# A change to a kernel

A Trainium2 kernel in raw Bass. Each change is traced through the code before it is run; then its result is given, and at the end why.

## The inputs

From the reference program:

~~~python
D_MODEL = 1024
BATCH = 1
SEQ = 1024
DEPTH = 1
DEC_BATCH = 8
DEC_SEQ = 4
PAST_LEN = 2048
PAGE_SIZE = 128
RWKV_HEAD_DIM = 64
RWKV_HEADS = D_MODEL // RWKV_HEAD_DIM
RWKV_WIDTH = RWKV_HEADS * RWKV_HEAD_DIM
DECAY_LORA = 64
AAA_LORA = 64
GATE_LORA = 128
LNX_EPS = 64e-5
RWKV_COLS = 3 * RWKV_WIDTH + DECAY_LORA + AAA_LORA + GATE_LORA
ATTN_HEAD_DIM = 64
HEADS_PER_GROUP = 4
WINDOWS = (128, 512, 2048)
DILATIONS = (1, 4, 16)
N_GROUPS = len(WINDOWS)
ATTN_WIDTH = N_GROUPS * HEADS_PER_GROUP * ATTN_HEAD_DIM
ATTN_OUT_WIDTH = HEADS_PER_GROUP * ATTN_HEAD_DIM
ATTN_SCALE = ATTN_HEAD_DIM ** -0.5
BLOCK = 128
NEG = -1e30
D_FF = 4 * D_MODEL
PLE_DIM = 256
NORM_EPS = 1e-6
IN_COLS = RWKV_COLS + 3 * ATTN_WIDTH + 2 * D_MODEL
kernel_name = "rwkv7_dilated_swa_hybrid_step"
~~~

The reference program's inputs, by name, type and shape:

~~~text
x_prompt: float32 [1, 1024, 1024]
x_sample: float32 [8, 4, 1024]
cache_kv_g0: float32 [1, 8, 128, 2, 4, 64]
cache_kv_g1: float32 [1, 8, 512, 2, 4, 64]
cache_kv_g2: float32 [1, 8, 2048, 2, 4, 64]
state_wkv: float32 [1, 8, 16, 64, 64]
state_shift: float32 [1, 8, 3328]
p_prompt: float32 [1, 1, 1024, 256]
p_sample: float32 [1, 8, 4, 256]
norm_mix: float32 [1, 1024]
w_in: float32 [1, 1024, 7680]
shift_mu: float32 [1, 3328]
decay_w0: float32 [1, 1024]
decay_w2: float32 [1, 64, 1024]
aaa_a0: float32 [1, 1024]
aaa_a2: float32 [1, 64, 1024]
gate_g2: float32 [1, 128, 1024]
k_k: float32 [1, 1024]
k_a: float32 [1, 1024]
r_k: float32 [1, 16, 64]
lnx_w: float32 [1, 1024]
lnx_b: float32 [1, 1024]
w_branch_rwkv: float32 [1, 1024, 1024]
w_branch_attn: float32 [1, 256, 1024]
w_out: float32 [1, 1024, 1024]
norm_mlp: float32 [1, 1024]
w_ff1: float32 [1, 1024, 4096]
w_ff2: float32 [1, 4096, 1024]
norm_ple: float32 [1, 1024]
w_ple: float32 [1, 256, 1024]
w_ple_gate: float32 [1, 1024, 1024]
norm_final: float32 [1024]
~~~

## The kernel

This version passes the check below. Parts that the changes do not touch are left out, as marked.

~~~python
import concourse.bass as bass
from concourse import mybir
from contextlib import ExitStack
F32 = mybir.dt.float32
F32R = mybir.dt.float32r
ACT = mybir.ActivationFunctionType
ALU = mybir.AluOpType
AXX = mybir.AxisListType.X
P = 128
D = 1024
KT = D // P
SEQ = 1024
DB, DS = 8, 4
NS = DB * DS
T = SEQ + NS
NT = 3
TT = T // NT
HD = 64
PAIRS = 8
RT = 26
GROUPS, HPG = 3, 4
DIL = (1, 4, 16)
STEP = (1, 4, 8)
AW = HPG * HD
BL = 128
NB = SEQ // BL
C = 64
QC = 4
QUADS = SEQ // (C * QC)
QT = QC * C
# ... lines 31 to 33 left out
LEVELS = 6
SLEVELS = 2
FFQ = 8
FFT = 4 * KT // FFQ
# ... lines 38 to 69 left out
    def done(self, name, ins):
        assert self.names[self.at % len(self.names)] == name, (name, self.names[self.at % len(self.names)])
        self.at += 1
        ins.then_inc(self.sem, 1)
    def wait(self, eng, name, turn):
        eng.wait_ge(self.sem, turn * len(self.names) + ((self.first + self.ahead) * len(self.names) + self.names.index(name) + 1))
# ... lines 76 to 103 left out
class RmsNorm:
    def __init__(self, nc, name, x, gain, cst, out, psum, ctx, top, low=None):
        sb = lambda n, *s: ctx.enter_context(nc.sbuf_tensor(f"{name}_{n}", [P, *s], F32))
        sem = lambda n: top.enter_context(nc.semaphore(f"{name}_{n}"))
# ... lines 108 to 113 left out
    def ready(self, eng, k):
        eng.wait_ge(self.normed if self.low is None else self.low_done, k + 1)
# ... lines 116 to 136 left out
    def scalar_high(self, act):
        for k in range(KT):
            act.wait_ge(self.normed, k + 1)
            self.nc.scalar.activation(self.out[:, k, :], self.full[:, k % 2, :], ACT.Copy).then_inc(self.high_done, 1)
# ... lines 141 to 184 left out
def attention_projection(nc, top, g, hT, wa, wb, wa_in, wb_in, tables_in, psum, qT, kT, vtok, vnew, k_out, v_out, prefetch):
    with ExitStack() as ctx:
        sem = lambda n: top.enter_context(nc.semaphore(f"{n}{g}"))
        full, evac, v_full, v_evac, stored = (sem(n) for n in ("qk_full", "qk_evac", "v_full", "v_evac", "kv_stored"))
        with nc.Block() as block:
# ... lines 190 to 224 left out
            def _(act):
                for i in range(4):
                    act.wait_ge(full, i + 1)
                    dst = (qT if i < 2 else kT)[:, i % 2, :]
                    nc.scalar.activation(thirds(dst), psum[:, 3 * (i % 2):3 * (i % 2) + 3, 0:TT], ACT.Copy, scale=HD ** -0.5 if i < 2 else 1.0).then_inc(evac, 1)
# ... lines 230 to 235 left out
def prompt_counts(nc, top):
    sem = lambda n: top.enter_context(nc.semaphore(f"att_{n}"))
    names = {"pool": ["q0", "q1"], "score": ["scores"], "pe": ["pt", "pv"], "vec": ["mask", "max"], "out": ["o"], "act": ["e0", "e1", "e2", "e3", "pt"]}
    return [Steps(sem(n), names[n], ahead=2) for n in names], sem("zero"), [sem(f"stored{s}") for s in range(2)]
def attention_prompt(nc, top, g, counts, psum, qT, kT, vtok, att, ident, scratch, prefetch):
    with ExitStack() as ctx:
        sb = lambda n, *s: ctx.enter_context(nc.sbuf_tensor(f"{n}{g}", [P, *s], F32))
# ... lines 243 to 247 left out
        (pool_s, score_s, pe_s, vec_s, out_s, act_s), zero, stored = counts
# ... lines 249 to 287 left out
        with nc.Block() as block:
            @block.gpsimd
            def _(pool):
                if g == 0:
                    pool_s.begin(pool)
                pool.wait_ge(zero, g + 1)
# ... lines 294 to 310 left out
            def _(pe):
# ... lines 312 to 315 left out
                def scores(t, f, both, s, k):
# ... lines 317 to 319 left out
                    for h in range(HPG):
                        if g == 0:
                            keys = dilated(kT[:, h // 2, 0:SEQ], 0, f - 1 if both else f, nk)
                        elif g == 1:
                            keys = dilated(kT[:, h // 2, 0:SEQ], 1, f, nk, 0)
                        else:
                            keys = dilated(kT[:, h // 2, 0:SEQ], 2, f, nk)
# ... lines 327 to 346 left out
            def _(vec):
# ... lines 348 to 351 left out
                nc.vector.memset(qz[:, :, :, :, :], 0.0).then_inc(zero, 1)
# ... lines 353 to 361 left out
                def values(t, f, both, s, k):
                    pe_s.wait(vec, "pv", t)
                    out_s.done("o", nc.vector.tensor_copy(stage[:, s, 0:AW], O))
# ... lines 365 to 396 left out
def sample_scores(nc, top, g, psum, qT, kT, att, K, k_in, scores):
    tt = 1 if g == 0 else DS
    with ExitStack() as ctx:
        Q = ctx.enter_context(nc.sbuf_tensor(f"sq{g}", [P, 2, NS, 32], F32))
        sem = lambda n: top.enter_context(nc.semaphore(f"samp_{n}{g}"))
        k_new, q_up, full, done = (sem(n) for n in ("k_new", "q_up", "full", "done"))
# ... lines 403 to 426 left out
def sample_attention(nc, top, ctx, psum, att, ident, scores, vnew, V, v_in, v2_in, attn):
    sb = lambda n, s: ctx.enter_context(nc.sbuf_tensor(n, s, F32))
# ... lines 429 to 432 left out
    sem = lambda n: top.enter_context(nc.semaphore(f"sa_{n}"))
# ... lines 434 to 450 left out
    def placing(act):
        act.wait_ge(summed, 1)
        for hp in range(2):
            for h in range(2):
                rows = slice(h * HD, (h + 1) * HD)
                src = psum[rows, 2 + hp, 0:P].rearrange("p (n h) -> p h n", h=HPG)[:, 2 * hp + h, :]
                nc.scalar.activation(attn[rows, hp, SEQ:T], src, ACT.Copy).then_inc(placed, 1)
# ... lines 458 to 485 left out
def attention_ends(nc, top, psum, ident, scratch, attn, prefetch, samples):
    with ExitStack() as ctx:
        sb = lambda n, *s: ctx.enter_context(nc.sbuf_tensor(n, [P, NB, *s], F32))
        rows = sb("cg_rows", GROUPS, STG)
        w, wd, nmin, den = sb("cg_w", GROUPS, HPG), sb("cg_wd", GROUPS, HPG), sb("cg_min", HPG), sb("cg_den", HPG)
        sem = lambda n: top.enter_context(nc.semaphore(f"cg_{n}"))
        loaded, chain, exped, summed, turned, placed = (sem(n) for n in ("loaded", "chain", "exped", "summed", "turned", "placed"))
        sample_vector, sample_scalar, sample_placing, sample_tensor, sample_last = samples(ctx)
        with nc.Block() as block:
# ... lines 495 to 500 left out
            def _(vec):
# ... lines 502 to 518 left out
                for n in range(NB):
                    vals = rows[:, n, :, 0:AW].rearrange("p g (h e) -> p g h e", h=HPG)
                    nc.vector.tensor_tensor(vals, vals, w[:, n, :, :][:, :, :, None].to_broadcast([P, GROUPS, HPG, HD]), ALU.mult).then_inc(chain, 1)
# ... lines 522 to 526 left out
            def _(act):
# ... lines 528 to 530 left out
                for n in range(NB):
                    act.wait_ge(turned, n + 1)
                    nc.scalar.activation(attn[:, :, n * BL:(n + 1) * BL], psum[:, 4 + n % 2, 0:2 * BL].rearrange("p (a t) -> p a t", a=2), ACT.Copy).then_inc(placed, 1)
# ... lines 534 to 545 left out
def rwkv_lora_inputs(nc, top, hT, w_lora, shift0, vec_sb, mu1, cst, psum, low, shift_sb):
    with ExitStack() as ctx:
        sb = lambda n, s: ctx.enter_context(nc.sbuf_tensor(n, s, F32))
        w = sb("lora_w", [P, KT, 2 * P])
        raw = sb("lora_raw", [P, 2, 1 + T])
        part = sb("lora_part", [P, 2, T])
        sem = lambda n: top.enter_context(nc.semaphore(n))
        loaded, full, evac, lerp, kept, zero, done = (sem(f"lora_{n}") for n in ("loaded", "full", "evac", "lerp", "kept", "zero", "done"))
        with nc.Block() as block:
# ... lines 555 to 563 left out
            def _(act):
                for i in range(2):
                    acc = psum[:, 3 * i:3 * i + 3, 0:TT]
                    act.wait_ge(full, i + 1)
                    nc.scalar.activation(thirds(raw[:, i, 1:1 + T]), acc, ACT.Copy).then_inc(evac, 1)
                    nc.scalar.activation(thirds(part[:, i, :]), acc, ACT.Copy, scale=mu1[:, 24 + i:25 + i]).then_inc(evac, 1)
                act.wait_ge(lerp, 2)
                nc.scalar.activation(low[0:HD, 0, :], low[0:HD, 0, :], ACT.Tanh).then_inc(done, 1)
# ... lines 572 to 574 left out
            def _(pool):
                for i in range(2):
                    pool.wait_ge(evac, 2 * i + 1)
                    nc.gpsimd.tensor_copy(shift_sb[:, 24 + i, 0:1], raw[:, i, SEQ:SEQ + 1]).then_inc(kept, 1)
                    nc.gpsimd.tensor_copy(shift_sb[:, 24 + i, 1:9], raw[:, i, SEQ + DS:1 + T:DS]).then_inc(kept, 1)
            @block.vector
            def _(vec):
                nc.vector.memset(raw[:, :, 0:1], 0.0).then_inc(zero, 1)
                vec.wait_ge(zero, 1)
                for i in range(2):
                    mu = vec_sb[:, VEC["shift_mu"] + 24 + i:VEC["shift_mu"] + 25 + i]
                    vec.wait_ge(evac, 2 * i + 2)
                    nc.vector.scalar_tensor_tensor(low[:, i, :], raw[:, i, 0:T], mu, part[:, i, :], ALU.mult, ALU.add).then_inc(lerp, 1)
                    vec.wait_ge(lerp, 2 * i + 1)
                    nc.vector.scalar_tensor_tensor(low[:, i, SEQ:T:DS], shift0[:, 24 + i, :], mu, part[:, i, SEQ:T:DS], ALU.mult, ALU.add).then_inc(lerp, 1)
def rwkv_pairs(nc, top, hT, w_pair, shift0, s0T, vec_sb, mu1, ka1, cst, psum, low, shift_sb, out, wkv_p, wkv_s):
    with ExitStack() as ctx:
        sb = lambda n, *s: ctx.enter_context(nc.sbuf_tensor(n, [P, *s], F32))
        w3, lora_w, gate_w = sb("rkv_w", KT, 3 * P), sb("lora2_w", P), sb("gate_w", P)
        raws = [sb(f"raw_{z}", 1 + T) for z in "rkv"]
        bonus, rinv, norm, centred, bias = sb("bonus", T), sb("rinv", T), sb("norm", T), sb("centred", T), sb("bias", 2)
        zr, zk, zv, sg, cs, pp, pr, av, kkn = (sb(n, T) for n in ("zr", "zk", "zv", "sg", "cs", "pp", "pr", "av", "kkn"))
        mixed = (zr, zk, zv)
        H0, second = [sb("H0", QC, P), sb("H1", QC, P)], centred[:, 0:2 * QC * P].rearrange("p (h c t) -> p h c t", h=2, c=QC)
# ... lines 599 to 611 stand in the diff
        level = cst("level").rearrange("p (l c) -> p l c", l=LEVELS)
        tok8 = cst("tok8")
        half = (slice(0, HD), slice(HD, P))
        accA, accB = psum[:, 0:3, :], psum[:, 3:6, :]
        bank = lambda i: psum[:, i, :]
        G = [bank(0).rearrange("p (c t) -> p c t", c=QC), bank(1).rearrange("p (c t) -> p c t", c=QC)]
# ... lines 618 to 620 left out
        inv = [m.rearrange("p (c t) -> p c t", c=QC) for m in (bank(4)[:, 0:QT], bank(4)[:, QT:2 * QT], bank(5)[:, 0:QT])]
        side = lambda i: bank(6 + i % 2)[:, 0:TT]
        ahead = [bank(6)[:, 0:TQ], bank(7)[:, 0:TQ], bank(6)[:, 0:TQ]]
        RH, UU, SS = inv
        def steps(name, names, ahead=1):
            return Steps(top.enter_context(nc.semaphore(name)), names, ahead)
        zero = top.enter_context(nc.semaphore("rwkv_zero"))
# ... lines 628 to 630 left out
        pe_n = steps("pe_next", ["r", "k", "v"])
        act_n = steps("act_next", ["r", "k", "v"])
        tri = lambda n: [f"{n}{i}" for i in range(NT)]
        pe_p = steps("pe_pair", [*tri("decay"), *tri("aaa"), *tri("ksum")])
        act_p = steps("act_pair", ["bias_w", "bias_a", "part_k", "part_r", *tri("sig_w"), "part_v", *tri("sig_a"), "ksq", "t1", "ln", "rn", "pp", "pr", "pi"])
        vec_p = steps("vec_pair", ["lerp_k", "cum", "before", *tri("nmax"), "lerp_r", "lerp_v", "s_zero0", "s_zero1", "kkn", "bb", "kmod"])
# ... lines 637 to 657 stand in the diff
        vec_o = steps("vec_post", ["rkk", *tri("bon"), "yc", "yn", "yb", "out"])
        act_o = steps("act_post", ["sq", "ln", "rs"])
        all_steps = {"pe": [pe_n, pe_g, pe_p, pe_q, pe_s, pe_o], "act": [act_n, act_p, act_q, act_s, act_o], "vec": [vec_p, vec_h, vec_q, vec_s, vec_o], "pool": [pool_p, pool_q, pool_s]}
# ... lines 661 to 666 left out
        with nc.Block() as block:
            @block.sync
            def _(sp):
# ... lines 670 to 673 left out
                def pair(j):
                    pe_o.wait(sp, "gate", j - 1)
                    sp.dma_start(gate_w[:, :], w_pair[bass.ds(j, 1), :, 3 * KT * P + P:WPAIR].rearrange("o p c -> p (o c)")).then_inc(gw_in, 16)
                    vec_s.wait(sp, "s1", j - 1)
                    pe_s.wait(sp, "y", j - 1)
                    for h in range(2):
                        sp.dma_start(SVs[half[h], h, :, :], s0T[bass.ds(j, 1), half[h], :, :].rearrange("o p b v -> p (o b) v")).then_inc(s0_in, 16)
                    if not isinstance(j, int) or j < PAIRS - 1:
                        pe_p.wait(sp, "aaa2", j)
                        lora(j + 1)
                    if not isinstance(j, int):
                        pe_n.wait(sp, "v", (j + 1) * QUADS + (QUADS - 1))
                        rkv(j + 2)
                    vec_q.wait(sp, f"s1{QC - 1}", j * QUADS + (QUADS - 1))
                    for h in range(2):
                        sp.dma_start(wkv_p[bass.ds(j, 1), half[h], :].rearrange("o p v -> p (o v)"), SV[half[h], 0, h, :]).then_inc(sp_out, 16)
                    vec_s.wait(sp, "dec", j)
                    sp.dma_start(wkv_s[bass.ds(j, 1), :, :, :].rearrange("o p b v -> p (o b) v"), Rx[:, :, :]).then_inc(ss_out, 16)
                rkv(0)
# ... lines 693 to 699 stand in the diff
                sp.wait_ge(sp_out, 32 * PAIRS)
                sp.wait_ge(ss_out, 16 * PAIRS)
            @block.gpsimd
            def _(pool):
                for s in all_steps["pool"]:
                    s.begin(pool)
                def ahead_of(j):
                    for n, z in ((1, "k"), (0, "r"), (2, "v")):
                        raw = raws[n]
                        act_n.wait(pool, "v", j * QUADS + (QUADS - 1))
                        pool_p.done(f"keep_{z}", nc.gpsimd.tensor_copy(shift_sb[:, bass.ds(j + n * KT, 1), 0:1].rearrange("p a b -> p (a b)"), raw[:, SEQ:SEQ + 1]))
                        pool_p.done(f"keep8_{z}", nc.gpsimd.tensor_copy(shift_sb[:, bass.ds(j + n * KT, 1), 1:9].rearrange("p a b -> p (a b)"), raw[:, SEQ + DS:1 + T:DS]))
                        act_p.wait(pool, f"part_{z}", j)
# ... lines 713 to 719 stand in the diff
                        pe_q.wait(pool, "tk", n - 1)
                        pe_s.wait(pool, "tk", j - 1)
                        pool_q.done("b", nc.gpsimd.tensor_tensor(BK[:, :, 0:3:2, :], quad_cols(av, q)[:, :, None, :].to_broadcast([P, QC, 2, C]), quad_cols(cs, q)[:, :, None, :].to_broadcast([P, QC, 2, C]), ALU.mult))
                        pool_q.done("k", nc.gpsimd.tensor_tensor(BK[:, :, 1, :], quad_cols(zk, q), quad_cols(cs, q), ALU.mult))
                    tail = slice(SEQ, T)
                    pe_q.wait(pool, "tk", j * QUADS + (QUADS - 1))
                    pool_s.done("b", nc.gpsimd.tensor_tensor(BK[:, 0, 0:3:2, 0:NS], av[:, None, tail].to_broadcast([P, 2, NS]), cs[:, None, tail].to_broadcast([P, 2, NS]), ALU.mult))
                    pool_s.done("k", nc.gpsimd.tensor_tensor(BK[:, 0, 1, 0:NS], zk[:, tail], cs[:, tail], ALU.mult))
# ... lines 728 to 734 stand in the diff
            def _(act):
                for s in all_steps["act"]:
                    s.begin(act)
# ... lines 738 to 744 stand in the diff
                    def part(n, z):
                        act_p.done(f"part_{z}", nc.scalar.activation(mixed[n][:, :], raws[n][:, 1:1 + T], ACT.Copy, scale=mu1[:, bass.ds(j + n * KT, 1)]))
                    act_n.wait(act, "v", j * QUADS + (QUADS - 1))
# ... lines 748 to 750 left out
                    act_p.done("bias_w", nc.scalar.activation(bias[:, 0:1], col("decay_w0", j), ACT.Copy))
# ... lines 752 to 783 left out
                def pair(j, more):
                    piece = ahead_of(j + 1) if more else iter(())
                    def keys(st, pe_t, n, c):
                        pe_t.wait(act, "tk", n)
                        st.done("kb", nc.scalar.activation(KB[:, c, :, :], TK[:, c, :, :], ACT.Copy))
                    def values(st, pe_t, n, c, samples):
                        pe_t.wait(act, "vt", n)
                        if samples:
                            for h in range(2):
                                o = half[1 - h]
                                st.done(f"sv{h}", nc.scalar.activation(SVs[o, h, :, :], VT[o, 0, :][:, None, :].to_broadcast([HD, DB, HD]), ACT.Copy))
                            for h in range(2):
                                st.done(f"v{h}", nc.scalar.activation(UV[half[1 - h], 0, h, :], VT[half[1 - h], 0, :], ACT.Copy))
                        else:
# ... lines 798 to 818 stand in the diff
                            vec_p.wait(act, "lerp_v", j)
                            pe_q.wait(act, f"y{QC - 1}", n - 1)
                            pe_s.wait(act, "y", j - 1)
# ... lines 822 to 828 stand in the diff
                                if c:
                                    vec_q.wait(act, f"s1{c - 1}", n)
                                else:
                                    vec_q.wait(act, f"s1{QC - 1}", n - 1)
# ... lines 833 to 836 left out
                                pe_q.wait(act, f"u{c}", n)
                                act_q.done(f"u1_{c}", nc.scalar.activation(UV[HD:P, c, 1, :], UU[HD:P, c, :], ACT.Copy))
                                if more and c == 1:
                                    evacuate(1, (j + 1) * QUADS + q, q)
                            pe_q.wait(act, f"y{QC - 1}", n)
                            act_q.done("y", nc.scalar.activation(quad_cols(kkn, q), Y[:, :, :], ACT.Copy))
                            if more:
                                evacuate(2, (j + 1) * QUADS + q, q)
                    nq = j * QUADS + (QUADS - 1)
                    pe_q.wait(act, f"y{QC - 1}", nq)
# ... lines 847 to 853 stand in the diff
                    pe_s.wait(act, "y", j)
                    act_s.done("y", nc.scalar.activation(kkn[:, SEQ:T], Y[:, 0, 0:NS], ACT.Copy))
                    next(piece, None)
# ... lines 857 to 859 left out
                    act_o.done("ln", nc.scalar.activation(thirds(rinv[:, :]), accA[:, :, 0:TT], ACT.Ln, scale=1.0 / HD, bias=cst("lnx_eps")))
                    act_o.wait(act, "ln", j)
# ... lines 862 to 881 stand in the diff
                        st.done(f"m{h}", nc.vector.tensor_tensor(Hs[h][o, c, :], G[h][o, c, :], bc(m[o, :]), ALU.mult))
                def mask_rb(st, c, m, bc):
                    for h in range(2):
                        st.done(f"rb{h}", nc.vector.tensor_tensor(RB[half[h], c, h, :], G[h][half[h], c, C:P], bc(m[half[h], C:P]), ALU.mult))
                def doubling(st, pe_t, act_t, n, c, levels, bc, fill=lambda: None):
                    pe_t.wait(vec, "G0", n)
                    st.done("g0", nc.vector.tensor_tensor(Gs[:, c, :], inv[0][:, c, :], bc(level[:, 0, :]), ALU.mult))
                    st.wait(vec, "g0", n)
# ... lines 890 to 892 left out
                    st.wait(vec, "xa1", n)
                    st.done("xt0", nc.vector.tensor_tensor(XT[:, c, :], XT[:, c, :], bc(ident2), ALU.add))
                    fill()
                    for i in range(1, levels):
                        pe_t.wait(vec, f"G{i}", n)
                        st.done(f"g{i}", nc.vector.tensor_tensor(Gs[:, c, :], inv[0][:, c, :], bc(level[:, i, :]), ALU.mult))
                        if i < levels - 1:
                            pe_t.wait(vec, f"W{i}", n)
                            st.done(f"x{i}", nc.vector.tensor_tensor(X[:, c, :], inv[1][:, c, :], X[:, c, :], ALU.add))
                        pe_t.wait(vec, f"WT{i}", n)
# ... lines 903 to 905 left out
                def ahead_of(j):
# ... lines 907 to 917 left out
                    vec_p.done("before", nc.vector.tensor_tensor(pp[:, :], cs[:, :], sg[:, :], ALU.subtract))
# ... lines 919 to 926 left out
                    pe_q.wait(vec, f"y{QC - 1}", j * QUADS - 1)
# ... lines 928 to 938 left out
                def pair(j, more):
                    piece = ahead_of(j + 1) if more else iter(())
                    over = lambda m: m[:, None, :].to_broadcast([m.shape[0], QC, m.shape[1]])
                    every = slice(0, QC)
                    def operands(q):
# ... lines 944 to 950 left out
                        act_q.wait(vec, f"sp1{QC - 1}", n - 2)
                        vec_q.wait(vec, f"s1{QC - 1}", n - 2)
# ... lines 953 to 962 left out
                    for q in range(QUADS):
# ... lines 964 to 966 left out
                        pe_q.wait(vec, f"y{QC - 1}", n - 1)
                        vec_q.wait(vec, f"s1{QC - 1}", n - 1)
# ... lines 969 to 975 left out
                        for c in range(QC):
                            pe_q.wait(vec, f"rhs{c}", n)
                            vec_q.done(f"rhs{c}", nc.vector.tensor_copy(rhs[:, c, :], RH[:, c, :]))
                            pe_q.wait(vec, f"u{c}", n)
                            vec_q.done(f"u0{c}", nc.vector.tensor_copy(UV[0:HD, c, 0, :], UU[0:HD, c, :]))
                            pe_q.wait(vec, f"s{c}", n)
                            act_q.wait(vec, f"sp1{c}", n)
# ... lines 983 to 991 left out
                    pe_q.wait(vec, f"y{QC - 1}", j * QUADS + (QUADS - 1))
# ... lines 993 to 1031 left out
                    vec_o.done("yb", nc.vector.scalar_tensor_tensor(bonus[:, :], rinv[:, :], col("lnx_b", j), bonus[:, :], ALU.add, ALU.add))
                    vec_o.wait(vec, "yb", j)
                    pe_o.wait(vec, "gate", j)
# ... lines 1035 to 1048 stand in the diff
                        for k in range(KT):
                            mm = nc.tensor.matmul(ahead[z], w3[:, k, z * P:(z + 1) * P], hT[:, k, bass.ds(q * TQ, TQ)], start=k == 0, stop=k == KT - 1)
                            if k == KT - 1:
                                pe_n.done("rkv"[z], mm)
                            yield
# ... lines 1054 to 1061 stand in the diff
                            yield
                def token_major(st, n, chunks, act_t):
                    for c in chunks:
                        for h in range(2):
                            last = nc.tensor.matmul(TK[:, c, h, :], BK[:, c, h:h + 2, :], ident[:, half[h]], start=True, stop=True)
                    st.done("tk", last)
                    yield
                    act_t.wait(pe, "vs", n)
                    for c in chunks:
                        for h in range(2):
# ... lines 1072 to 1077 stand in the diff
                    for i in range(levels):
# ... lines 1079 to 1085 stand in the diff
                        if i == 0:
                            after_first()
                            fill(FILL["G0"])
# ... lines 1089 to 1105 stand in the diff
                    pe.wait_ge(lw_in, 16 * j + 16)
                    for n in range(NT):
                        if n < 2:
                            vec_o.wait(pe, f"bon{1 + n}", j - 1)
                            act_n.wait(pe, "v", j * QUADS + (QUADS - 1))
# ... lines 1111 to 1123 left out
                def pair(j, more):
                    piece = ahead_of(j + 1) if more else iter(())
# ... lines 1126 to 1131 left out
                    for q in range(QUADS):
# ... lines 1133 to 1135 left out
                        def fill(count):
                            for _ in range(count):
                                next(product_ahead, None)
                        inverse(pe_q, n, range(QC), vec_q, act_q, LEVELS, fill, vec_h)
                        fill(FILL["inverse"])
                        act_q.wait(pe, "v1", n)
                        vec_h.wait(pe, "m1", n)
                        act_q.wait(pe, "y", n - 1)
                        for c in range(QC):
                            if c:
                                vec_q.wait(pe, f"s1{c - 1}", n)
                            elif q:
                                vec_q.wait(pe, f"s1{QC - 1}", n - 1)
                            else:
                                vec_p.wait(pe, "s_zero1", j)
                            for h in range(2):
                                mm = nc.tensor.matmul(RH[half[h], c, :], Hs[h][:, c, 0:C], SV[:, c, h, :], start=True, stop=True)
                            pe_q.done(f"rhs{c}", mm)
# ... lines 1154 to 1163 stand in the diff
                            vec_q.wait(pe, f"u0{c}", n)
                            act_q.wait(pe, f"u1_{c}", n)
                            for h in range(2):
                                mm = nc.tensor.matmul(SS[half[h], c, :], KB[:, c, h, :], UV[:, c, h, :], start=True, stop=True)
                            pe_q.done(f"s{c}", mm)
# ... lines 1169 to 1174 left out
                    act_q.wait(pe, "y", nq)
                    vec_q.wait(pe, f"s1{QC - 1}", nq)
                    nothing = lambda count: None
                    vec_o.wait(pe, "rkk", j)
                    if more:
                        act_n.wait(pe, "v", (j + 1) * QUADS + (QUADS - 1))
# ... lines 1181 to 1186 left out
                    for _ in grams(pe_s, j, range(1), H[0], vec_s, pool_s):
                        pass
                    next(piece, None)
# ... lines 1190 to 1203 stand in the diff
                    pe_s.done("s", mm)
                    for h in range(2):
                        nc.tensor.matmul(Y[half[h], 0, 0:NS], UV[:, 0, h, :], RB[:, 0, h, 0:NS], start=True, stop=False)
                        for b in range(DB):
                            mm = nc.tensor.matmul(Y[half[h], 0, DS * b:DS * b + DS], SVs[:, h, b, :], H[0][h][:, 0, C + DS * b:C + DS * b + DS], start=False, stop=b == DB - 1)
# ... lines 1209 to 1219 left out
                    for n in range(NT):
                        mm = nc.tensor.matmul(accB[:, n, 0:TT], gate_w[:, :], low[:, 1, cols(n)], start=True, stop=True)
# ... lines 1222 to 1228 stand in the diff
    return nc.scalar.activation(parts[0][:, s, :], raw[:, s, 0:KT * P], ACT.Copy)
def split_low(nc, raw, parts, s):
    return nc.gpsimd.tensor_tensor(parts[1][:, s, :], raw[:, s, 0:KT * P], parts[0][:, s, :].bitcast(F32), ALU.subtract)
def gated_stage(nc, top, name, w_src, width, tiles, psum, x, out, add, low=None, norm=None):
    nb = len(tiles)
    with ExitStack() as ctx:
        sb = lambda n, *s: ctx.enter_context(nc.sbuf_tensor(f"{name}_{n}", [P, *s], F32))
# ... lines 1236 to 1243 left out
        w_in = [top.enter_context(nc.semaphore(f"{name}_w_in{s}")) for s in range(2)]
        pe_s = Steps(top.enter_context(nc.semaphore(f"{name}_pe")), [f"{m}{i}" for i in range(nb) for m in ("gate", "branch")], ahead=2)
        act_s = Steps(top.enter_context(nc.semaphore(f"{name}_act")), [f"gate{i}" for i in range(nb)] + (["high"] if low is not None else []), ahead=2)
        vec_s = Steps(top.enter_context(nc.semaphore(f"{name}_vec")), [f"mul{i}" for i in range(nb)] + [f"add{i}" for i in range(nb - 1 + add)] + (["low"] if low is not None else []), ahead=2)
# ... lines 1248 to 1343 left out
def residual_projection(nc, top, name, w_src, psum, src, x, x_src):
    with ExitStack() as ctx:
        raw = ctx.enter_context(nc.sbuf_tensor(f"{name}_raw", [P, 2, KT * P], F32))
        parts = [ctx.enter_context(nc.sbuf_tensor(f"{name}_{n}", [P, 2, KT * P], F32R)) for n in ("high", "low")]
        acc = [psum[:, 0:3, :], psum[:, 3:6, :]]
        w_in = [top.enter_context(nc.semaphore(f"{name}_w_in{s}")) for s in range(2)]
        pe_s = Steps(top.enter_context(nc.semaphore(f"{name}_pe")), ["full"], ahead=2)
        act_s = Steps(top.enter_context(nc.semaphore(f"{name}_act")), ["high"], ahead=2)
        pool_s = Steps(top.enter_context(nc.semaphore(f"{name}_pool")), ["low"], ahead=2)
        vec_s = Steps(top.enter_context(nc.semaphore(f"{name}_vec")), ["add"], ahead=2)
        x_in = top.enter_context(nc.semaphore(f"{name}_x_in"))
        with nc.Block() as block:
            @block.sync
            def _(sp):
                with sp.Fori(0, KT // 2) as i:
                    for s in range(2):
                        pool_s.wait(sp, "low", 2 * i + s - 2)
                        sp.dma_start(raw[:, s, :], w_src[bass.ds(2 * i + s, 1), :, :].rearrange("o p c -> p (o c)")).then_inc(w_in[s], 16)
# ... lines 1362 to 1396 left out
def mlp(nc, top, w_src, psum, h, ff, x, norm):
    with ExitStack() as ctx:
        raw = ctx.enter_context(nc.sbuf_tensor("ff_raw", [P, 2, KT * P], F32))
# ... lines 1400 to 1402 left out
        w_in = [top.enter_context(nc.semaphore(f"ff_w_in{s}")) for s in range(2)]
        ups, downs, chunks = range(FFT), range(KT), range(2 * FFT)
        pe_s = Steps(top.enter_context(nc.semaphore("ff_pe")), [f"up{c}" for c in ups] + [f"down{m}" for m in downs])
        high_s = Steps(top.enter_context(nc.semaphore("ff_w_high_done")), [f"high{c}" for c in chunks])
        pool_s = Steps(top.enter_context(nc.semaphore("ff_w_low_done")), [f"low{c}" for c in chunks])
        act_s = Steps(top.enter_context(nc.semaphore("ff_act")), [f"{n}{c}" for c in ups for n in ("relu", "square", "high")])
        vec_s = Steps(top.enter_context(nc.semaphore("ff_vec")), [f"low{c}" for c in ups] + [f"add{m}" for m in downs])
# ... lines 1410 to 1412 left out
        with nc.Block() as block:
            @block.sync
            def _(sp):
                with sp.Fori(0, FFQ) as q:
                    for c in chunks:
                        before, turn = chunk(c - 2, q)
                        pool_s.wait(sp, f"low{before}", turn)
                        sp.dma_start(raw[:, c % 2, :], w_src[bass.ds(2 * FFT * q + c, 1), :, :].rearrange("o p c -> p (o c)")).then_inc(w_in[c % 2], 16)
# ... lines 1421 to 1491 left out
def program(nc, ins, outs):
    with ExitStack() as ctx:
        sb = lambda n, s: ctx.enter_context(nc.sbuf_tensor(n, s, F32))
# ... lines 1495 to 1505 left out
        sem = lambda n: ctx.enter_context(nc.semaphore(n))
        cst = lambda n: cst_sb[:, CST[n][0]:CST[n][1]]
        gain = lambda n: vec_sb[:, VEC[n]:VEC[n] + KT]
        with nc.sbuf_tensor("x_in", [P, KT, T], F32) as x_in:
# ... lines 1510 to 1519 left out
        with ExitStack() as c1:
# ... lines 1521 to 1525 left out
            V = [sb1(f"sample_v{g}", [P, DB, 1 if g == 0 else DS, AW]) for g in range(GROUPS - 1)]
# ... lines 1527 to 1533 left out
            with ExitStack() as c2:
# ... lines 1535 to 1541 left out
                for g in range(GROUPS):
# ... lines 1543 to 1545 left out
                    values = [(V[g][:, :, :, :], ins[f"vc{g}"], v_in)] if g < GROUPS - 1 else []
# ... lines 1547 to 1576 left out
        with nc.sbuf_tensor("y", [P, KT, T], F32) as y:
# ... lines 1578 to 1618 left out
def _layout(np, a):
# ... lines 1620 to 1626 left out
    q0, k0, v0, g0 = rw, rw + 3 * AW, rw + 6 * AW, rw + 9 * AW
    heads = lambda c: [w_in[:, c + AW * g:c + AW * (g + 1)] for g in range(GROUPS)]
# ... lines 1629 to 1658 left out
def _results(np, r):
    y = r["yT"].transpose(2, 1, 0).reshape(T, D)
    kv_p, kv_s = [], []
    for g, keep in enumerate((128, 512, SEQ)):
# ... lines 1663 to 1670 left out
        vs = r["v_new"][:, g].reshape(DB, DS, HPG, HD)
# ... lines 1672 to 1677 left out
def kernel(**inputs):
# ... lines 1679 to 1683 left out
    ins = {k[3:]: nc.dram_tensor(k, v.shape, F32, kind="ExternalInput").ap() for k, v in arrays.items()}
# ... lines 1685 to 1689 left out
~~~

## The check

Each version is built for the chip and then run in the instruction-level simulator with its race detector on. The run must end, and the outputs must be finite and agree with the reference within bounds. A version can fail by a data race, a semaphore race, a deadlock, NaN or inf, wrong values, a read of memory that it has not written, or a refusal by the build. The simulator fills memory that was never written with NaN and refuses most reads of bytes that still belong to an earlier tile.

## Change 1, to the kernel above

~~~diff
--- before.py
+++ after.py
@@ -599,13 +599,13 @@
         H = [[m[:, :, :] for m in H0], [second[:, h, :, :] for h in range(2)]]
         BK = sb("BK", QC, 3, C)
         KB = sb("KB", QC, 2, C)
-        LT = sb("LT", QC, P)
+        LT = sb("LT", QC, C)
         RB = sb("RB", QC, 2, C)
-        Gs, Gd, X, XT, XTd = sb("Gs", QC, C), sb("Gd", QC, P), sb("X", QC, C), sb("XT", QC, C), sb("XTd", QC, P)
+        Gs, X, XT, SP = sb("Gs", QC, C), sb("X", QC, C), sb("XT", QC, C), sb("SP", C)
         SU = sb("SU", QC, 2, 2, C)
         SV, UV = SU[:, :, 0, :, :], SU[:, :, 1, :, :]
         rhs, PC = sb("rhs", QC, C), sb("PC", 2, QC)
-        Vs, SP = rhs, Gs[:, 0, :]
+        Vs = rhs
         SVs, UVx, Rx = sb("SVs", 2, DB, HD), sb("UVx", 2, DB, HD), sb("Rx", DB, HD)
         ident, ident2 = cst("ident"), cst("ident2")
         ones2, gram, gram_s, reset = cst("ones2"), cst("gram"), cst("gram_s"), cst("reset")
@@ -637,21 +637,20 @@
         pool_p = steps("pool_pair", [f"{m}_{z}" for z in "krv" for m in ("keep", "keep8", "first")])
         inv_pe = lambda levels: ["G0", "tk"] + [m if m == "vt" else f"{m}{i}" for i in range(1, levels) for m in (("G", "vt", "W", "WT") if i == 1 else ("G", "W", "WT")) if not (m == "W" and i == levels - 1)]
         inv_vec = lambda levels: ["g0", "x0", "xa0", "xa1", "xt0"] + [f"{m}{i}" for i in range(1, levels) for m in ("g", "x", "xt") if not (m == "x" and i == levels - 1)]
-        inv_act = lambda levels, v: ["xd0_0", "xd1_0", "kb"] + [f"{m}_{i}" for i in range(1, 2) for m in ("gd0", "gd1", "xd0", "xd1")] + v + [f"{m}_{i}" for i in range(2, levels) for m in ("gd0", "gd1", "xd0", "xd1")]
         pe_g = steps("pe_gram", ["gram0", "gram1"])
         vec_h = steps("vec_first", ["r0", "r1", "a0", "a1", "pc", "l0", "l1", "m0", "m1"])
         pe_q = steps("pe_quad", [*inv_pe(LEVELS), *[f"{m}{c}" for c in range(QC) for m in ("rhs", "u", "s", "y")]])
         vec_q = steps("vec_quad", ["rb0", "rb1",
                                    *inv_vec(LEVELS),
                                    *[f"{m}{c}" for c in range(QC) for m in ("rhs", "u0", "s0", "s1")]], ahead=2)
-        act_q = steps("act_quad", ["vs", *inv_act(LEVELS, ["v0", "v1"]),
+        act_q = steps("act_quad", ["vs", "kb", "v0", "v1",
                                    *[f"{m}{c}" for c in range(QC) for m in ("sp0", "sp1", "u1_")], "y"], ahead=2)
         pool_q = steps("pool_quad", ["b", "k"])
         pe_s = steps("pe_samp", ["gram0", "gram1", *inv_pe(SLEVELS), "rhs", "u", "s", "y"])
         vec_s = steps("vec_samp", ["r0", "r1", "a0", "a1", "l0", "l1", "m0", "m1", "rb0", "rb1",
                                    *inv_vec(SLEVELS),
                                    "sel", "rhs", "u0", "ux0", "ux1", "s0", "s1", "dec"])
-        act_s = steps("act_samp", ["vs", *inv_act(SLEVELS, ["sv0", "sv1", "v0", "v1"]),
+        act_s = steps("act_samp", ["vs", "kb", "sv0", "sv1", "v0", "v1",
                                    "u1", "y"])
         pool_s = steps("pool_samp", ["b", "k"])
         pe_o = steps("pe_post", [*tri("bonus"), "mean", "var", "gate"])
@@ -678,10 +677,10 @@
                     pe_s.wait(sp, "y", j - 1)
                     for h in range(2):
                         sp.dma_start(SVs[half[h], h, :, :], s0T[bass.ds(j, 1), half[h], :, :].rearrange("o p b v -> p (o b) v")).then_inc(s0_in, 16)
-                    if not isinstance(j, int) or j < PAIRS - 1:
+                    if j < PAIRS - 1:
                         pe_p.wait(sp, "aaa2", j)
                         lora(j + 1)
-                    if not isinstance(j, int):
+                    if j < PAIRS - 2:
                         pe_n.wait(sp, "v", (j + 1) * QUADS + (QUADS - 1))
                         rkv(j + 2)
                     vec_q.wait(sp, f"s1{QC - 1}", j * QUADS + (QUADS - 1))
@@ -693,7 +692,7 @@
                 lora(0)
                 pe_n.wait(sp, "v", QUADS - 1)
                 rkv(1)
-                with sp.Fori(0, PAIRS - 2) as j:
+                for j in range(0, PAIRS - 2):
                     pair(j)
                 for j in (PAIRS - 2, PAIRS - 1):
                     pair(j)
@@ -713,7 +712,7 @@
                         pool_p.wait(pool, f"keep8_{z}", j)
                         pool_p.done(f"first_{z}", nc.gpsimd.tensor_copy(raw[:, SEQ:T:DS], shift0[:, bass.ds(j + n * KT, 1), :].rearrange("p a b -> p (a b)")))
                 def pair(j, more):
-                    with pool.Fori(0, QUADS) as q:
+                    for q in range(0, QUADS):
                         n = j * QUADS + q
                         act_p.wait(pool, "pi", j)
                         vec_p.wait(pool, "kmod", j)
@@ -728,7 +727,7 @@
                     if more:
                         ahead_of(j + 1)
                 ahead_of(0)
-                with pool.Fori(0, PAIRS - 1) as j:
+                for j in range(0, PAIRS - 1):
                     pair(j, True)
                 pair(PAIRS - 1, False)
             @block.scalar
@@ -738,7 +737,7 @@
                 def evacuate(i, m, q):
                     pe_n.wait(act, "rkv"[i], m)
                     act_n.done("rkv"[i], nc.scalar.activation(raws[i][:, bass.ds(q * TQ + 1, TQ)], ahead[i], ACT.Copy))
-                with act.Fori(0, QUADS) as q:
+                for q in range(0, QUADS):
                     for i in range(3):
                         evacuate(i, q, q)
                 def ahead_of(j):
@@ -798,21 +797,7 @@
                             for h in range(2):
                                 o = half[1 - h]
                                 st.done(f"v{h}", nc.scalar.activation(SU[o, :, :, h, :], VT[o, :, None, :].to_broadcast([HD, QC, 2, HD]), ACT.Copy))
-                    def diagonals(st, pe_t, vec_t, n, c, levels, samples, fill=lambda: None):
-                        for i in range(levels):
-                            if i:
-                                vec_t.wait(act, f"g{i}", n)
-                                for h in range(2):
-                                    st.done(f"gd{h}_{i}", nc.scalar.activation(Gd[half[h], c, h * C:(h + 1) * C], Gs[half[h], c, :], ACT.Copy))
-                            vec_t.wait(act, f"xt{i}", n)
-                            for h in range(2):
-                                st.done(f"xd{h}_{i}", nc.scalar.activation(XTd[half[h], c, h * C:(h + 1) * C], XT[half[h], c, :], ACT.Copy))
-                            if i == 0:
-                                keys(st, pe_t, n, c)
-                                fill()
-                            if i == 1:
-                                values(st, pe_t, n, c, samples)
-                    with act.Fori(0, QUADS // 2) as i:
+                    for i in range(0, QUADS // 2):
                         for s in range(2):
                             q = 2 * i + s
                             n = j * QUADS + q
@@ -822,7 +807,8 @@
                             act_q.done("vs", nc.scalar.activation(Vs[:, :, :], quad_cols(zv, q), ACT.Copy))
                             pe_q.wait(act, f"y{QC - 1}", n - 1)
                             pe_s.wait(act, "y", j - 1)
-                            diagonals(act_q, pe_q, vec_q, n, slice(0, QC), LEVELS, False)
+                            keys(act_q, pe_q, n, slice(0, QC))
+                            values(act_q, pe_q, n, slice(0, QC), False)
                             if more:
                                 evacuate(0, (j + 1) * QUADS + q, q)
                             for c in range(QC):
@@ -847,7 +833,9 @@
                     act_s.done("vs", nc.scalar.activation(Vs[:, 0, 0:NS], zv[:, SEQ:T], ACT.Copy))
                     pe_q.wait(act, f"y{QC - 1}", nq)
                     next(piece, None)
-                    diagonals(act_s, pe_s, vec_s, j, 0, SLEVELS, True, lambda: next(piece, None))
+                    keys(act_s, pe_s, j, 0)
+                    next(piece, None)
+                    values(act_s, pe_s, j, 0, True)
                     next(piece, None)
                     pe_s.wait(act, "u", j)
                     act_s.done("u1", nc.scalar.activation(UV[HD:P, 0, 1, :], UU[HD:P, 0, :], ACT.Copy))
@@ -862,20 +850,20 @@
                     act_o.done("rs", nc.scalar.activation(rinv[:, :], rinv[:, :], ACT.Exp, scale=-0.5))
                 for _ in ahead_of(0):
                     pass
-                with act.Fori(0, PAIRS - 1) as j:
+                for j in range(0, PAIRS - 1):
                     pair(j, True)
                 pair(PAIRS - 1, False)
             @block.vector
             def _(vec):
                 for s in all_steps["vec"]:
                     s.begin(vec)
-                for z in (RB[HD:P, :, 0, :], RB[0:HD, :, 1, :], LT[:, :, :], Gd[:, :, :], XTd[:, :, :], *[raw[:, 0:1] for raw in raws]):
+                for z in (RB[HD:P, :, 0, :], RB[0:HD, :, 1, :], *[raw[:, 0:1] for raw in raws]):
                     nc.vector.memset(z, 0.0).then_inc(zero, 1)
-                vec.wait_ge(zero, 8)
+                vec.wait_ge(zero, 5)
                 def mask_lower(st, gram_t, n, c, m, bc):
                     for h in range(2):
                         gram_t.wait(vec, f"gram{h}", n)
-                        st.done(f"l{h}", nc.vector.tensor_tensor(LT[half[h], c, h * C:(h + 1) * C], G[h][half[h], c, 0:C], bc(m[half[h], 0:C]), ALU.mult))
+                        st.done(f"l{h}", nc.vector.tensor_tensor(LT[half[h], c, :], G[h][half[h], c, 0:C], bc(m[half[h], 0:C]), ALU.mult))
                 def mask_mixed(st, Hs, c, m, bc):
                     for h in range(2):
                         o = half[1 - h]
@@ -1035,14 +1023,14 @@
                     vec_o.done("out", nc.vector.tensor_tensor(out[:, bass.ds(j, 1), :].rearrange("p o (n c) -> p (o n) c", n=NT), accB[:, :, 0:TT], thirds(bonus[:, :]), ALU.mult))
                 for _ in ahead_of(0):
                     pass
-                with vec.Fori(0, PAIRS - 1) as j:
+                for j in range(0, PAIRS - 1):
                     pair(j, True)
                 pair(PAIRS - 1, False)
             @block.tensor
             def _(pe):
                 for s in all_steps["pe"]:
                     s.begin(pe)
-                pe.wait_ge(zero, 8)
+                pe.wait_ge(zero, 5)
                 def next_pair(m, q):
                     for z in range(3):
                         act_n.wait(pe, "vkr"[z], m - 1 if z < 2 else m)
@@ -1054,8 +1042,8 @@
                 def grams(st, n, chunks, Hs, vec_t, pool_t):
                     vec_t.wait(pe, "a1", n)
                     pool_t.wait(pe, "k", n)
-                    for h in range(2):
-                        for c in chunks:
+                    for c in chunks:
+                        for h in range(2):
                             last = nc.tensor.matmul(G[h][:, c, :], BK[half[h], c, h:h + 2, :], Hs[h][half[h], c, :], start=True, stop=True)
                             if c == chunks[-1]:
                                 st.done(f"gram{h}", last)
@@ -1072,6 +1060,10 @@
                             last = nc.tensor.matmul(VT[half[1 - h], c, :], Vs[:, c, :], ident[:, half[h]], start=True, stop=True)
                     st.done("vt", last)
                     yield
+                def heads(out_bank, stationary, moving, c):
+                    for h in range(2):
+                        last = nc.tensor.matmul(out_bank[half[h], c, :], stationary[half[h], c, :], ident2[half[h], :] if moving is None else moving[half[h], c, :], start=True, stop=True)
+                    return last
                 def inverse(st, n, chunks, vec_t, act_t, levels, fill, lower, after_first=lambda: None):
                     lower.wait(pe, "l1", n)
                     turned = token_major(st, n, chunks, act_t)
@@ -1079,7 +1071,7 @@
                         if i:
                             vec_t.wait(pe, f"x{i - 1}", n)
                         for c in chunks:
-                            last = nc.tensor.matmul(inv[0][:, c, :], LT[:, c, :], X[:, c, :] if i else ident2, start=True, stop=True)
+                            last = heads(inv[0], LT, X if i else None, c)
                         st.done(f"G{i}", last)
                         if i < 2:
                             next(turned)
@@ -1089,17 +1081,15 @@
                             continue
                         fill(FILL["G1"] if i == 1 else FILL["G"])
                         vec_t.wait(pe, f"g{i}", n)
-                        act_t.wait(pe, f"xd1_{i - 1}", n)
                         if i < levels - 1:
                             for c in chunks:
-                                last = nc.tensor.matmul(inv[1][:, c, :], XTd[:, c, :], Gs[:, c, :], start=True, stop=True)
+                                last = heads(inv[1], XT, Gs, c)
                             st.done(f"W{i}", last)
-                        act_t.wait(pe, f"gd1_{i}", n)
                         for c in chunks:
-                            last = nc.tensor.matmul(inv[2][:, c, :], Gd[:, c, :], XT[:, c, :], start=True, stop=True)
+                            last = heads(inv[2], Gs, XT, c)
                         st.done(f"WT{i}", last)
                 pe.wait_ge(w3_in, 16)
-                with pe.Fori(0, QUADS) as q:
+                for q in range(0, QUADS):
                     for _ in next_pair(q, q):
                         pass
                 def ahead_of(j):
@@ -1154,10 +1144,8 @@
                             for _ in range(GRAM_AT[2 * c]):
                                 next(next_grams, None)
                             fill(FILL["rhs"][c])
-                            if c == 0:
-                                act_q.wait(pe, f"xd1_{LEVELS - 1}", n)
                             vec_q.wait(pe, f"rhs{c}", n)
-                            pe_q.done(f"u{c}", nc.tensor.matmul(UU[:, c, :], XTd[:, c, :], rhs[:, c, :], start=True, stop=True))
+                            pe_q.done(f"u{c}", heads(UU, XT, rhs, c))
                             for _ in range(GRAM_AT[2 * c + 1]):
                                 next(next_grams, None)
                             fill(FILL["u"][c])
@@ -1190,14 +1178,14 @@
                     inverse(pe_s, j, range(1), vec_s, act_s, SLEVELS, nothing, vec_s, lambda: next(piece, None))
                     act_s.wait(pe, "v1", j)
                     vec_s.wait(pe, "rb1", j)
-                    act_s.wait(pe, f"xd1_{SLEVELS - 1}", j)
+                    vec_s.wait(pe, f"xt{SLEVELS - 1}", j)
                     pe.wait_ge(s0_in, 32 * j + 32)
                     next(piece, None)
                     for h in range(2):
                         mm = nc.tensor.matmul(psum[half[h], 0, :], H[0][h][:, 0, 0:C], SVs[:, h, :, :], start=True, stop=True)
                     pe_s.done("rhs", mm)
                     vec_s.wait(pe, "rhs", j)
-                    pe_s.done("u", nc.tensor.matmul(UU[:, 0, :], XTd[:, 0, :], rhs[:, 0, :], start=True, stop=True))
+                    pe_s.done("u", heads(UU, XT, rhs, 0))
                     vec_s.wait(pe, "ux1", j)
                     for h in range(2):
                         mm = nc.tensor.matmul(psum[half[h], 1, :], KB[:, 0, h, :], UVx[:, h, :, :], start=True, stop=True)
@@ -1222,7 +1210,7 @@
                     pe_o.done("gate", mm)
                 for _ in ahead_of(0):
                     pass
-                with pe.Fori(0, PAIRS - 1) as j:
+                for j in range(0, PAIRS - 1):
                     pair(j, True)
                 pair(PAIRS - 1, False)
 def split_high(nc, raw, parts, s):
~~~

### Trace

1. Hunks in order.
- 599: `LT` shrinks to [P, QC, C], `Gd` and `XTd` go, and `SP` becomes its own [P, C] buffer instead of `Gs[:, 0, :]`.
- 637: `inv_act` goes. `act_q` becomes vs, kb, v0, v1, then sp0/sp1/u1_ per c, then y. `act_s` becomes vs, kb, sv0, sv1, v0, v1, u1, y.
- 678, 693, 713, 728, 738, 798, 862, 1035, 1089, 1222: hardware loops become Python loops, and the sync engine's guards become integer comparisons.
- 798, 822, 847: `diagonals` is replaced by `keys` then `values`.
- 862: memsets go from 8 to 5, and `mask_lower` writes `LT[half[h], c, :]`.
- 1054: `grams` has c outside h.
- 1072, 1079, 1089: `heads` issues two half-array matmuls, and the waits on xd1 and gd1 go.
- 1154, 1190: `UU` comes from `heads(UU, XT, rhs, c)`, and the sample's xd1 wait becomes `xt1`.

2. Space. Per partition, `LT` loses 1024 bytes, `Gd` 2048 and `XTd` 2048, and `SP` adds 256. The net is 4864 bytes less.

3. Unrolling. Sync called `rkv(j + 2)` for loop values 0..5 and not for 6 and 7, and `j < PAIRS - 2` selects the same ones. `lora(j + 1)` ran for j = 0..6, and `j < PAIRS - 1` agrees. `Steps.wait` takes turn times name count, so n = 4j+q gives the same values: QUADS = 1024/256 = 4. `done` checks `names[self.at % len(self.names)]`, which holds when every trip is traced in order. The printed lines of the act quad loop hold no `next(piece)`, so a generator is not pulled more often than before.

4. Name order. A regular quad emits vs, kb from `keys`, v0 and v1 from `values`, then three names per c and y. The sample emits vs, kb, sv0, sv1, v0, v1, u1, y. Both match the new lists. Whether a line left out still names xd or gd is not visible; the printed ones do not.

5. Arithmetic of `heads`. The old `LT` was block diagonal, so LT.T @ X gave head h in partitions half[h] with only its own 64-row block. The new call multiplies `stationary[half[h], c, :]` [64, 64] by `moving[half[h], c, :]` [64, 64] into `out_bank[half[h], c, :]`. That is the same block. `XTd`/`Gs`, `Gd`/`XT` and `XTd`/`rhs` turn into `XT`/`Gs`, `Gs`/`XT` and `XT`/`rhs` in the same roles. `ident2[half[h], :]` is 64 wide, as `XT[:, c, :]` plus `bc(ident2)` shows.

6. Can the two halves collide in PSUM? Head 0 writes partitions 0-63 and head 1 writes 64-127 of one bank, from row tiles 0 and 64. The Trainium skill's PSUM page quotes a vendor rule that forbids different row tiles in one bank at once, yet says column tiles may share a bank on disjoint partitions; its measured error is per bank × quadrant. Quadrants {0,1} and {2,3} are disjoint, and `start=True` clears bits only in the quadrants written. On the measured rule no collision follows. The vendor wording leaves some doubt about a checker that counts banks only.

7. Level trips. At i = 1, PE waits x0, writes G1 in bank 4, waits g1, and writes W1 in bank 4 from `XT` and `Gs`. Is `XT` ready without xd1_0? `vec_quad` order is g0, x0, xa0, xa1, xt0, g1, so the count for g1 includes xt0. WT1 in bank 5 reads `Gs` from g1 and `XT` from xt0. The vector engine rewrites `XT` only after `pe_t.wait(vec, f"WT{i}", n)`, and `Gs` only after `G{i+1}`, which PE issues after WT{i}. The TensorE page says matmuls complete in program order, so both reads are finished. At i = 5 there is no W, and WT5 follows g5. For bank 4, W{i} follows g{i}'s read and G{i+1} follows x{i}'s read. For bank 5, WT{i} follows g{i}, hence xt{i-1}.

8. `UU` now reads `XT`, not `XTd`. Is xt5 finished? `vec_q.wait(pe, f"rhs{c}", n)` counts past xt5, since inv_vec precedes rhs0. Can the next quad overwrite `XT` while u3 reads it? The vector engine's x and xa steps come after g0, which waits PE's G0 of n+1, later than u3 of n. In the sample, `xt1` is waited directly and rhs again.

9. Act lost its waits on g and xt; what did they order for sp0/sp1? `SP` is rewritten only after `s1{c-1}` or `s1{QC-1}` of n-1, so the vector reader is done. `PC` for n is written at "pc", before l1 in `vec_first`. PE passes `lower.wait(pe, "l1", n)` before tk, and act waits tk, so "pc" is ordered by chain. For q = 0 the zeroed `SV` comes from s_zero0/1, before kmod. Pool's b and k wait kmod, grams wait pool k, and l1 waits the gram. The chain reaches act through tk.

10. `KB` and `SU` are written after `pe_q.wait(act, f"y{QC - 1}", n - 1)`, so SS and Y of n-1 have read them. PE waits v1, after kb, before RH, so TK and VT have also been read. `Vs` is `rhs`: act fills it after y3 of n-1, thus after u3 read it, and vt reads it before PE can raise rhs0, which the vector engine awaits before overwriting it.

11. Sample act. Are `SVs` halves free for sv0/sv1? vt of j follows PE's y of j-1, whose matmuls are the last to read them. `next(piece)` keeps its place relative to keys and values, but act no longer knows xt0 and xt1 of j. At tk, act still knows l1, rkk (PE's `vec_o.wait(pe, "rkk", j)`) and pool's gram operands; at vt it also knows x0. The pieces' own waits, but for the printed one on `act_n`, lie in lines 748 to 750 and 752 to 783, left out. Whether one relied on xt1 for something the vector fill reads, `zv` for instance, cannot be settled from the print.

12. `grams`. The eight matmuls alternate banks 0 and 1, with gram0 at the seventh and gram1 at the eighth, keeping name order. Bank 1 is now written earlier, at the second matmul. Could rb1 of n still be reading it? These matmuls run in the c loop of n, after PE waited g5 of n; rb0 and rb1 are the first names of that list. When l0 reads bank 0, at most bank 1 of the two is still being written. Each trip still yields once, so GRAM_AT counts hold.

13. Unwritten bytes. The removed memsets cover `LT`, `Gd` and `XTd`. The new `LT` has no off-diagonal part: l0 writes 0-63 and l1 writes 64-127, all 64 columns, before G0. The sample uses c = 0 only. Two RB memsets plus three raw columns make 5, matching both `wait_ge(zero, 5)`. SP's halves come from sp0 and sp1, and the vector engine waits `sp1{c}`.

14. Deadlock. PE now waits less on act. Act reaches `evacuate(0, ...)` after vt instead of after xt5, so bank 6 is released earlier. It waits PE's r, which PE emits without needing a later act step, since z = 0 waits only v of m-1. No cycle is added.

15. Weighing. No fault follows from the printed lines. The riskiest new access is u3 reading `XT` directly; rhs{c} closes its read and G0 of n+1 closes its overwrite. The remaining doubts are the shared bank in `heads` and the sample-phase pieces, whose failure would be a data race. The forecast is a pass.

Verdict before the run: it passes the check (chance of passing: 77 in 100).

### Result

The version passed the check. It also gave the right result on a Trainium2 chip.

## Why change 1 passed

A near version deadlocked:

~~~text
DeadlockException: Deadlock detected!
simulate(): machine quiescent with 13 timeline(s) still parked — deadlock:
  The program has branches, so an instruction said to be still to come may never run.
  Core 0: PE is stuck at I-9977 (EventSemaphore, just before kernel.py:1047): rkv_w_in (Sem173) is 32 and must be >= 48. Everything found on this core that adds to it has run; SP I-3026 (DMACopy, kernel.py:670) is the last in program order.
  Core 0: DVE is stuck at I-5776 (TensorTensor, kernel.py:866): pe_gram (Sem185) is 10 and must be >= 11. PE I-9985 (Matmult, kernel.py:1047) would add 1, but comes 8 instructions after I-9977, where PE is stuck; 55 more instructions would add to it.
[cut]
~~~

From that version to this one:

~~~diff
--- before.py
+++ after.py
@@ -678,8 +678,8 @@
                     for h in range(2):
                         sp.dma_start(SVs[half[h], h, :, :], s0T[bass.ds(j, 1), half[h], :, :].rearrange("o p b v -> p (o b) v")).then_inc(s0_in, 16)
-                    if not isinstance(j, int) or j < PAIRS - 1:
+                    if j < PAIRS - 1:
                         pe_p.wait(sp, "aaa2", j)
                         lora(j + 1)
-                    if not isinstance(j, int):
+                    if j < PAIRS - 2:
                         pe_n.wait(sp, "v", (j + 1) * QUADS + (QUADS - 1))
                         rkv(j + 2)
~~~

The easiest break was the sync engine's prefetch of the next weights. In the kernel above, `with sp.Fori(0, PAIRS - 2) as j` gave `pair` a `j` that is not an int, so `if not isinstance(j, int):` let `rkv(j + 2)` through for 0..5 and blocked it for the two Python trips 6 and 7. Once the loop is `for j in range(0, PAIRS - 2):`, every `j` is an int and the old guard is false on every trip.

The near version shows this. Only `rkv(0)` and `rkv(1)` are issued, and its message finds PE waiting for rkv_w_in, 32 against 48, with everything that adds to it already run. Two loads at 16 each make 32, and the third never comes. DVE then waits for pe_gram behind PE. That rkv_w_in is the name of `w3_in` is likely; its creation is left out.

`if j < PAIRS - 2:` issues `rkv(2)` to `rkv(7)`, six loads, eight in all. `if j < PAIRS - 1:` gives `lora` 1 to 7, as the old guard also would. The deciding rule is from the code: a guard on the Python type of a loop index alone changes meaning when the loop is unrolled.

The half-array matmuls of `heads` also passed, in the simulator and on the chip.

The trace in hindsight. Step 3 decided it: it enumerated `rkv(j + 2)` for 0..5 and not for 6 and 7, and found that `j < PAIRS - 2` selects the same trips. That is the exact point at which the near version hangs, though the step did not carry it on to the semaphore value of 48.

The run settles step 6's doubt about `heads` writing two quadrant pairs of one bank from two row tiles: the checker accepted it, and the chip run was right. Step 11's doubt about the sample pieces rested on left-out lines; the pass shows no race there. Step 4's possible leftover xd or gd name is also excluded, because the build went through.

To carry over. When a hardware loop is unrolled into a Python loop, check every guard that tests the type of the loop index, and recount the loads it lets through against the semaphore value the consumer waits for.
